# A change to a kernel

A Trainium2 kernel in raw Bass. Each change is traced through the code before it is run; then its result is given, and at the end why.

## The inputs

From the reference program:

~~~python
D_MODEL = 1024
BATCH = 1
SEQ = 256
DEPTH = 2
BLOCK = 128
EPS = 1e-6
NEG = -1e30
MLA_HEADS = 8
MLA_Q_RANK = 256
MLA_KV_RANK = 128
MLA_NOPE = 64
MLA_ROPE = 32
MLA_V = 64
MLA_WIDTH = MLA_HEADS * MLA_V
ROPE_THETA = 10000.0
SWA_HEADS = 8
SWA_KV_HEADS = 2
SWA_GROUP = SWA_HEADS // SWA_KV_HEADS
SWA_HEAD_DIM = 64
SWA_WINDOW = 128
SWA_WIDTH = SWA_HEADS * SWA_HEAD_DIM
SWA_KV_WIDTH = SWA_KV_HEADS * SWA_HEAD_DIM
DIFF_HEADS = 4
DIFF_HEAD_DIM = 64
DIFF_WIDTH = DIFF_HEADS * 2 * DIFF_HEAD_DIM
REL_BUCKETS = 32
REL_MAX_DIST = 128
REL_HEADS = SWA_HEADS + DIFF_HEADS
N_BRANCH = 3
IN_SPLITS = (MLA_Q_RANK, MLA_KV_RANK, MLA_ROPE, MLA_WIDTH,
             SWA_WIDTH, SWA_KV_WIDTH, SWA_KV_WIDTH, SWA_WIDTH,
             DIFF_WIDTH, DIFF_WIDTH, DIFF_WIDTH, DIFF_WIDTH,
             N_BRANCH * D_MODEL)
IN_COLS = sum(IN_SPLITS)
N_EVEN = (DEPTH + 1) // 2
N_ODD = DEPTH // 2
LRU_WIDTH = D_MODEL // 2
LRU_BLOCKS = 8
LRU_BLOCK = LRU_WIDTH // LRU_BLOCKS
TOP_K = 2
def setup_inputs(seed=0):
    out = dict(first_inputs(seed))
    for name, value in second_inputs(seed + 1).items():
        if name != "x":
            out[name + "_2"] = value
    return out
def setup_inputs(seed=0):
    import zlib
    import numpy as np
    out = dict(_drawn_inputs(seed))
    spreads = {}
    factors = {'g_q': 4.65,
     'sink': 8.0,
     'norm_mix_2': 2.936,
     'norm_ffn_2': 2.77,
     'norm_final_2': 8.11,
     'ev_ga_b_2': 8.0,
     'ev_gx_b_2': 8.0,
     'ev_f_b_2': 15.131,
     'od_gate_b_2': 5.156,
     'od_head_norm_2': 4.667}
    for name, (base, spread) in spreads.items():
        noise = np.random.default_rng([zlib.crc32(name.encode()), seed]).standard_normal(out[name].shape)
        drawn = base * np.exp(spread * noise) if base else spread * noise
        out[name] = __import__('jax').numpy.asarray(drawn.astype(out[name].dtype))
    for name, factor in factors.items():
        out[name] = (out[name] * factor).astype(out[name].dtype)
    return out
~~~

## The kernel

This version passes the check below. Parts that the changes do not touch are left out, as marked.

~~~python
from contextlib import ExitStack
import numpy as np
import concourse.bass as bass
from concourse import mybir
F32 = mybir.dt.float32
F32R = mybir.dt.float32r
I32 = mybir.dt.int32
U32 = mybir.dt.uint32
ALU = mybir.AluOpType
ACT = mybir.ActivationFunctionType
AX_X = mybir.AxisListType.X
P = 128
EPS = 1e-6
NEG = -1e30
HEAD = 64
ROPE = 32
def lam_init(layer):
    return 0.8 - 0.6 * float(np.exp(-0.3 * layer))
def shape_constants(S):
# ... lines 20 to 28 left out
    inv = np.float32(10000.0) ** (-np.arange(0, ROPE, 2, dtype=np.float32) / np.float32(ROPE))
# ... lines 30 to 32 left out
    for j in range(P):
        if j % ROPE < ROPE // 2:
            rot[j + ROPE // 2, j] = -1.0
        else:
            rot[j - ROPE // 2, j] = 1.0
# ... lines 38 to 47 left out
    before = (j < i)
# ... lines 49 to 53 left out
class Ticks:
    def __init__(self, known):
        self.known, self.counts = known, {}
    def tick(self, sem, *step, by=1):
        self.counts[sem.name] = self.counts.get(sem.name, 0) + by
        self.counts[(sem.name, *step)] = self.counts[sem.name]
        return by
    def when(self, sem, *step):
        return self.known.get((sem.name, *step), 1)
def two_blocks(nc, A, C, out, known):
    _, S, D = A["x"].shape
# ... lines 65 to 70 left out
    tick, when = ticks.tick, ticks.when
# ... lines 72 to 82 left out
    def sem(name):
        return ctx.enter_context(nc.semaphore(name))
# ... lines 85 to 146 left out
    before, iota = mean[256], mean[128]
    flat = place(3 * KD * S)
    gates = split(flat, 24, S)
    lines = flat[:, 0:512]
    onehot_sb, window_sb = flat[0:32, 5248:5760], None
    table = place(12, 384)
# ... lines 153 to 156 left out
    krope = place(S)
    qn, qr, kn = place(4, S), place(2, S), place(4, S)
    va = place(NT, 512)
    o = {"a": z["a"], "b": z["b"], "c": kn}
# ... lines 161 to 170 left out
    def q_full(i):
        return qn[:, i] if i < 4 else qr[:, i - 4] if i < 6 else gates[:, 12 + i]
    def k_full(i):
        return kn[:, i] if i < 4 else gates[:, 16 + i]
# ... lines 175 to 258 left out
    lines_out, table_in = sem("lines_out"), sem("table_in")
    slot_loaded = [sem(f"slot_loaded{i}") for i in range(RING)]
    consts_set, rows_ready = sem("consts_set"), sem("rows_ready")
    psum_ready = sem("psum_ready")
    act_step, dve_step, ada_step = sem("act_step"), sem("dve_step"), sem("ada_step")
    weighted_step = sem("weighted_step")
    x_ready, h_ready, sq_ready, rstd_ready = sem("x_ready"), sem("h_ready"), sem("sq_ready"), sem("rstd_ready")
    upper_ready, lower_ready = sem("upper_ready"), sem("lower_ready")
    h_upper_ready, h_split = sem("h_upper_ready"), sem("h_split")
    left_hi_ready, left_ready = sem("left_hi_ready"), sem("left_ready")
    piece_hi_ready, piece_ready = sem("piece_hi_ready"), sem("piece_ready")
    lame_ready, root_ready = sem("lame_ready"), sem("root_ready")
# ... lines 271 to 277 stand in the diff
    stat_ready, probT_ready, o_ready = sem("stat_ready"), sem("probT_ready"), sem("o_ready")
    oc_ready, y_ready, yo_ready = sem("oc_ready"), sem("y_ready"), sem("yo_ready")
    lru_act, lru_dve, lru_pool = sem("lru_act"), sem("lru_dve"), sem("lru_pool")
    flog_spread, clog_sum, clog_rows = sem("flog_spread"), sem("clog_sum"), sem("clog_rows")
    clog_ready, hidden_ready, silu_ready = sem("clog_ready"), sem("hidden_ready"), sem("silu_ready")
    gla_act, gla_dve, gstate_ready = sem("gla_act"), sem("gla_dve"), sem("gstate_ready")
    gscore_ready, go_ready = sem("gscore_ready"), sem("go_ready")
    route_ready, route_act = sem("route_ready"), sem("route_act")
    tok_ready, loaded_norm = sem("tok_ready"), sem("loaded_norm")
    pos_ready = sem("pos_ready")
    item_products, item_scalar, item_vector = sem("item_products"), sem("item_scalar"), sem("item_vector")
    expert_loaded = [sem(f"expert_loaded{i}") for i in range(ERING)]
# ... lines 290 to 319 left out
    for l in range(L):
# ... lines 321 to 328 left out
        for key, a, b in edges:
            if key in ("qb", "zb"):
                for i in range(2):
                    src = cols("w_in", l, a, b)
                    item((key + "1" * i, l), None, (KD, 256), lambda tile: [
                        (tile[:, :, P * j + HEAD * g:P * j + HEAD * g + HEAD],
                         src[:, :, HEAD * (4 * g + 2 * i + j):HEAD * (4 * g + 2 * i + j) + HEAD])
# ... lines 336 to 338 left out
            elif key == "ckv":
                src = cols("w_in", l, a, b)
                item((key, l), None, (KD, 256), lambda tile: [(tile[:, :, 0:P], src[:, :, 0:P])] + [
                    (tile[:, :, P + ROPE * j:P + ROPE * j + ROPE], src[:, :, P:P + ROPE]) for j in range(4)])
            else:
                item((key, l), cols("w_in", l, a, b))
            if key == "qb":
                uq = cols("w_uq", l, 0, 768).rearrange("p k (h d) -> p k h d", d=HEAD + ROPE)
                item(("uq", l), None, (2, 768), lambda tile: [
                    (tile[:, k, a_:b_].rearrange("p (h d) -> p h d", h=8), uq[:, k, :, c_:d_])
                    for k in range(2) for a_, b_, c_, d_ in ((0, 512, 0, HEAD), (512, 768, HEAD, HEAD + ROPE))])
                ukv = A["w_ukv"][l].rearrange("p (h d) -> p h d", d=2 * HEAD)
                item(("ukv", l), None, (2, 512), lambda tile: [
                    (tile[:, j].rearrange("p (h d) -> p h d", h=8), ukv[:, :, HEAD * j:HEAD * j + HEAD])
# ... lines 353 to 360 left out
        for b, name in (("a", "w_o_mla"), ("b", "w_o_swa"), ("c", "w_o_diff")):
            for i in range(2):
                if b == "b":
                    rows_ = A[name][l].rearrange("(g k d) n -> g d k n", g=2, d=HEAD)[:, :, :, 512 * i:512 * i + 512]
                    item(("wo" + b, l, i), None, (4, 512), lambda tile: [
                        (tile[HEAD * g:HEAD * g + HEAD], rows_[g]) for g in range(2)])
# ... lines 367 to 426 left out
    def psum(eng, *key):
        eng.wait_ge(psum_ready, when(psum_ready, *key))
        return bank[known.get(("bank", *key), 0)]
# ... lines 430 to 444 left out
    SCALE = {"a": float(HEAD + ROPE) ** -0.5, "b": HEAD ** -0.5, "c": HEAD ** -0.5, "f": HEAD ** -0.5}
    def value_cols(b, i):
        if b == "c":
            return 128, i // 2, 0
        return (HEAD, i // 2, HEAD * (i % 2)) if b == "a" else (HEAD, i % 4, HEAD * (i // 4))
# ... lines 450 to 464 left out
    def after(q):
        steps = [("y", 0)] * (q == 1)
        for n in range(NBLK):
            if q == nth[3, n, 1] + 2:
                steps += [("add", 0)] * (n == 0) + [("hid", n)] + [("gateT", 0)] * (n == 1) + [("pick", 0)] * (n == 2)
            if n + 1 < NBLK and q == nth[1, n + 1, 1] + 2:
                steps += [("hT", n)]
        if q == NH - 1:
            steps += [("xe", 0), ("hT", NBLK - 1), ("xe", 1)]
        return steps
    def span(sem):
# ... lines 476 to 483 stand in the diff
        order = {"gemm": [0, 1, 2, 3], "attn": [4, 5, 6, 7], "acc": [4, 5, 6, 7]}
        turn = {"gemm": 0, "attn": 0}
        busy = {}
        def claim(group, key, freed_by, *step):
            n = order[group][turn[group] % 4]
            turn[group] += 1
            if n in busy:
                pe.wait_ge(busy[n][0], busy[n][1])
            busy[n] = (freed_by, when(freed_by, *step))
            ticks.counts[("bank", *key)] = n
            return bank[n]
# ... lines 495 to 500 left out
        def chunk(key, group, freed_by, step, K, left, right, cols=S, rows=P, base=0, fresh=None):
            b = claim(group, key, freed_by, *step)
            for k in range(K):
                if fresh:
                    pe.wait_ge(h_ready, when(h_ready, *fresh, k))
                m = nc.tensor.matmul(b[base:base + rows, 0:cols], left(k), right(k), start=(k == 0), stop=(k == K - 1))
            m.then_inc(psum_ready, wrote(*key))
            return b
# ... lines 509 to 525 left out
        def spread(key, first, n, freed_by, *step):
            pe.wait_ge(rstd_ready, when(rstd_ready, *key))
            b = claim("gemm", ("r", *key, first), freed_by, *step)
            for t in range(n):
                m = nc.tensor.matmul(b[:, P * t:P * t + P], rtok[:, first + t:first + t + 1].broadcast_to([P, P]), ident,
# ... lines 531 to 565 left out
                        upper_used[first[tile] + j] = ticks.counts["psum_ready"]
# ... lines 567 to 612 left out
        pe.wait_ge(ident_in, when(ident_in, "all"))
# ... lines 614 to 620 left out
        pe.wait_ge(loaded_rows, when(loaded_rows, "all"))
        b = claim("gemm", ("vecs",), vecs_ready, "all")
# ... lines 623 to 629 left out
        for a in range(2):
            w = take("ada", 0, 2 * ADA_MATMUL + a)
            for j in range(2):
                for k in range(KD):
                    m = nc.tensor.matmul(b[:, 2 * a + j:2 * a + j + 1], w[:, k, P * j:P * j + P],
                                         c_act[:, k:k + 1], start=(k == 0), stop=(k == KD - 1))
        m.then_inc(psum_ready, wrote("mod", 0, ADA_MATMUL))
        for a in range(2):
            release("ada", 0, 2 * ADA_MATMUL + a)
        def scores(u):
            br, l, i, _ = u
# ... lines 641 to 646 stand in the diff
                pe.wait_ge(kb_cleared, when(kb_cleared, l))
            else:
                pe.wait_ge(kc_halves, when(kc_halves, l))
            for t in range(NT):
                s = b[:, S * t:S * t + S]
                tok = slice(P * t, P * t + P)
                if br == "a":
                    m = nc.tensor.matmul(s, q_full(i)[0:HEAD + ROPE, tok], k_full(i)[0:HEAD + ROPE], start=True, stop=True)
                elif br == "b":
                    m = nc.tensor.matmul(s, qb[:, i % 4, tok], kb_half(i // 4), start=True, stop=True)
                else:
# ... lines 658 to 685 left out
        def run_units(us, between, behind):
            for n in range(len(us) + 2):
                if n < len(us):
                    scores(us[n])
                    between(n)
                else:
                    behind(n - len(us))
                if 0 < n <= len(us) and us[n - 1][3]:
                    turn_probs(us[n - 1])
                if n > 1 and us[n - 2][3]:
                    values(us[n - 2])
        wo_slot = {}
        def branch_out(br, l, c):
# ... lines 699 to 703 left out
            chunk(("wo" + br, l, c), "gemm", y_ready, (br, l, c), 4,
# ... lines 705 to 707 left out
        def modulation(l, i):
            b = claim("gemm", ("mod", l, i), modsum_ready, l, i)
            sums = ada_sum(l, i)
            pe.wait_ge(ada_ready, when(ada_ready, l, i))
            for a in range(2):
                for j in range(2):
                    m = nc.tensor.matmul(b[:, 2 * a + j:2 * a + j + 1], sums[:, a, P * j:P * j + P], ones_sb[:, 0:1],
                                         start=True, stop=True)
            m.then_inc(psum_ready, wrote("mod", l, i))
        for l in range(L):
            if l == 0:
                for i in range(3):
                    modulation(0, i)
# ... lines 721 to 726 left out
            if l == 0:
                pe.wait_ge(loaded_bias, when(loaded_bias, "all"))
                b = claim("gemm", ("lines",), const_ready, "lines")
                nc.tensor.matmul(b[0:12, :], rel_bias_sb, onehot_sb, start=True, stop=True)\
                    .then_inc(psum_ready, wrote("lines"))
            project((("ckv", l, 0), proj_ready, (("ckv", l), 0)))
            project((("kr", l), proj_ready, (("ckv", l), 1)))
            if l == 0:
# ... lines 735 to 737 left out
                nc.tensor.matmul(b[:, 0:2 * L], ones_sb[0:HEAD, 0:P], lamp[0:HEAD, :], start=True, stop=True)\
# ... lines 739 to 748 left out
            pe.wait_ge(loaded_tables, when(loaded_tables, "all"))
            chunk(("rotk", l), "gemm", rope_ready, ("k", l), 1, lambda k: rot, lambda k: krope)
            w = take("uq", l)
            pe.wait_ge(cn_ready, when(cn_ready, "q", l, 1))
            for m_ in range(4):
                chunk(("qn", l, m_), "gemm", proj_ready, ("qn", l, m_), 2,
                      lambda k: w[:, k, P * m_:P * m_ + P], lambda k: cq[:, k])
            for m_ in range(2):
                chunk(("qr", l, m_), "gemm", proj_ready, ("qr", l, m_), 2,
                      lambda k: w[:, k, 512 + P * m_:512 + P * m_ + P], lambda k: cq[:, k])
            release("uq", l)
            for m_ in range(2):
                pe.wait_ge(proj_ready, when(proj_ready, "qr", l, m_))
                chunk(("rotq", l, m_), "gemm", rope_ready, ("q", l, 4 * m_ + 3), 1, lambda k: rot, lambda k: qrope[:, m_])
# ... lines 763 to 769 stand in the diff
                nc.tensor.matmul(b, cq[:, 2, P * t:P * t + P], w[:, 1], start=True, stop=True)\
                    .then_inc(psum_ready, wrote("va", l, t))
            release("ukv", l)
            project((("kb", l, 0), proj_ready, (("kvb", l), 0)))
            project((("vbt", l), proj_ready, (("kvb", l), 1)))
            for name in ("zb", "qc", "kc", "vc", "zc"):
                for j in range(2):
                    if name == "vc":
                        project_tokens(("vc" + "1" * j, l), ("vc", l, j), proj_ready)
                        continue
                    for n in range(2):
                        project(((name, l, 2 * j + n), z_ready if name[0] == "z" else proj_ready,
# ... lines 782 to 788 left out
                if l == 0 and name in ("zb", "qc", "kc"):
                    modulation(*{"zb": (0, 4), "qc": (0, 5), "kc": (1, 0)}[name])
            def gate_share(n):
                project((("gcols", l, n), tanh_ready, (("gcols", l, n // 2), n % 2)))
                if (l, n) in SLOW_SUMS:
                    modulation(*SLOW_SUMS[l, n])
# ... lines 795 to 800 left out
            if l == 0:
                modulation(1, 1)
# ... lines 803 to 831 left out
        pe.wait_ge(flog_spread, when(flog_spread, "all"))
        chunk(("flog",), "gemm", clog_ready, ("flog",), KD, lambda k: flogw[:, k], lambda k: h[:, k],
# ... lines 834 to 841 left out
        pe.wait_ge(loaded_block2, when(loaded_block2, "all"))
        for g in range(2):
            for c in range(4):
                if g == 0:
                    pe.wait_ge(lru_dve, when(lru_dve, "conv", c))
                chunk(("lru", g, c), "gemm", lru_act, ("gate", g, c), 1, lambda k: lru_w[:, g, c], lambda k: xc[:, c])
# ... lines 848 to 863 left out
        def fox_values(i):
            c, row = i // 2, HEAD * (i % 2)
            if row == 0:
                fox_out[0] = claim("gemm", ("o", "f", c), left_ready, "mixed", 4 + c)
            b = fox_out[0][row:row + HEAD]
# ... lines 869 to 871 left out
            v = [vf[:, t, HEAD * i:HEAD * i + HEAD] for t in range(NT)]
# ... lines 873 to 889 left out
        pe.wait_ge(clog_rows, when(clog_rows, "all"))
# ... lines 891 to 952 left out
        chunk(("lr",), "gemm", proj_ready, ("lr",), KD, lambda k: w[:, k], lambda k: h[:, k], rows=16, fresh=("mix", 1))
        release("lr")
        for name in ("gq", "gk"):
            for c in range(4):
                project_piece((name + "1" * (c // 2),), c % 2, (name, c), proj_ready,
                              fresh=("mix", 1) if (name, c) == ("gq", 0) else None)
                if (name, c) == ("gq", 0):
                    pe.wait_ge(proj_ready, when(proj_ready, "lr"))
                    pe.wait_ge(loaded_gla, when(loaded_gla, "all"))
                    for d in range(4):
                        chunk(("glog", d), "gemm", gla_act, ("glog", d), 1, lambda k: w2lr[0:16, P * d:P * d + P],
# ... lines 964 to 1069 left out
        pe.wait_ge(loaded_moe, when(loaded_moe, "all"))
        pe.wait_ge(route_ready, when(route_ready, "chosen"))
        b = claim("gemm", ("pos",), pos_ready, "all")
# ... lines 1073 to 1101 left out
        m.then_inc(item_products, tick(item_products, by=max(span(item_products), 1)))
# ... lines 1103 to 1175 left out
    def _(act):
        def fetch(s, dst, src, **how):
            act.dma_start(dst, src, **how).then_inc(s, tick(s, by=16))
# ... lines 1179 to 1181 left out
        ticks.counts[("loaded_rows", "all")] = ticks.counts["loaded_rows"]
        act.wait_ge(consts_set, when(consts_set, "eps"))
        act.wait_ge(vecs_ready, when(vecs_ready, "all"))
        nc.scalar.activation(c_t, vec("c", 0, 8), ACT.Tanh, scale=0.5).then_inc(act_step, tick(act_step, "c"))
        def modulation(l, i):
            b = psum(act, "mod", l, i)
            if l > 0:
                act.wait_ge(mod_ready, when(mod_ready, "mod", l - 1))
            nc.scalar.activation(modsum[:, 4 * i:4 * i + 4], b[:, 0:4], ACT.Copy)\
                .then_inc(modsum_ready, tick(modsum_ready, l, i))
# ... lines 1192 to 1204 left out
        def piece_upper(n):
# ... lines 1206 to 1212 left out
            nc.scalar.activation(piece_tiles(n, *src.shape[1:])[0], src, ACT.Copy)\
                .then_inc(piece_hi_ready, tick(piece_hi_ready, n))
        def form_upper(n):
# ... lines 1216 to 1221 left out
            nc.scalar.activation(split(upper[:, n % PIECES], KD, P), upper_source(n)[0], ACT.Copy)\
# ... lines 1223 to 1225 left out
        def left_upper(key, k, src, *ready):
            act.wait_ge(*ready)
            nc.scalar.activation(left_hi[:, k], src, ACT.Copy).then_inc(left_hi_ready, tick(left_hi_ready, *key, k))
        def pair_uppers(key):
            for c in range(0, KD, 2):
                act.wait_ge(h_ready, when(h_ready, *key, c + 1))
                nc.scalar.activation(left_hi[:, c:c + 2], h[:, c:c + 2], ACT.Copy)\
# ... lines 1233 to 1241 left out
        def copy_out(key, dst, n=S):
            b = psum(act, *key)
            nc.scalar.activation(dst, b[0:dst.shape[0], 0:n], ACT.Copy).then_inc(proj_ready, tick(proj_ready, *key))
# ... lines 1245 to 1261 left out
        def turned_out(u):
# ... lines 1263 to 1267 left out
            nc.scalar.activation(probsT[:, n % 2].rearrange("p a b -> p (a b)"), b, ACT.Copy)\
                .then_inc(probT_ready, tick(probT_ready, br, l, i))
        def squared_out(u):
            br, l, i, _ = u
            if br == "c":
# ... lines 1273 to 1275 left out
                nc.scalar.activation(o["c"][:, i // 2], b[:, 0:S], ACT.Copy)\
                    .then_inc(oc_ready, tick(oc_ready, "sq", l, i // 2))
        def run_units(us, between):
            for n in range(len(us) + 2):
                if n < len(us):
                    exps(us[n])
                    between(n)
                if 0 < n <= len(us) and us[n - 1][3]:
                    turned_out(us[n - 1])
                if n > 1 and us[n - 2][3]:
                    squared_out(us[n - 2])
        def gate_share(l, n):
            half_tanh(("gcols", l, n), gates[:, n])
            if n < 20:
                form_behind(("gcols", l, n // 2), n % 2)
            if (l, n) in SLOW_SUMS:
                modulation(*SLOW_SUMS[l, n])
        for l in range(L):
# ... lines 1294 to 1303 left out
            if l == 0:
# ... lines 1305 to 1307 left out
                for n, name in enumerate(("lam_q1", "lam_k1", "lam_q2", "lam_k2")):
                    fetch(loaded_bias, lamv[0:HEAD, n], A[name].rearrange("l d -> d l"),
                          allow_slow_non_contiguous=True)
                ticks.counts[("loaded_bias", "all")] = ticks.counts["loaded_bias"]
# ... lines 1312 to 1319 left out
                ticks.counts[("loaded_tables", "all")] = ticks.counts["loaded_tables"]
                modulation(0, ADA_MATMUL)
                for i in range(2):
                    modulation(0, i)
                for n in range(2):
                    form_upper(n)
                modulation(0, 2)
                for c in range(0, KD, 2):
                    act.wait_ge(h_ready, when(h_ready, "pre", l, c + 1))
                    nc.scalar.activation(h_hi(c, 2), h[:, c:c + 2], ACT.Copy)\
                        .then_inc(h_upper_ready, two(h_upper_ready, "pre", l, c))
                for n in range(2, PIECES):
                    form_upper(n)
            for c, key in enumerate((("cq", l, 0), ("cq", l, 1), ("ckv", l, 0))):
                b = psum(act, *key)
                name = ("q", l, c) if c < 2 else ("kv", l, 0)
                nc.scalar.activation(sq[:, c], b[:, 0:S], ACT.Square).then_inc(sq_ready, tick(sq_ready, *name))
                copy_out(key, cq[:, c])
                form_behind((key[0], l), key[2])
            copy_out(("kr", l), krope)
# ... lines 1340 to 1353 stand in the diff
                copy_out(("qb", l, c), qb[:, c])
            def two_heads(name, c, dst):
                b = psum(act, name, l, c)
                nc.scalar.activation(dst(2 * c)[0:HEAD], b[0:HEAD, 0:S], ACT.Copy)
                nc.scalar.activation(dst(2 * c + 1)[0:HEAD], b[HEAD:P, 0:S], ACT.Copy)\
                    .then_inc(proj_ready, tick(proj_ready, name, l, c))
            for c in range(4):
                two_heads("qn", c, q_full)
            form_behind(("qb", l), 0)
# ... lines 1363 to 1377 stand in the diff
            nc.scalar.activation(kb_half(0)[0:HEAD], b[0:HEAD, 0:S], ACT.Copy)
            nc.scalar.activation(kb_half(1)[HEAD:P], b[HEAD:P, 0:S], ACT.Copy)\
                .then_inc(proj_ready, tick(proj_ready, "kb", l, 0))
            form_behind(("kvb", l), 0)
            copy_out(("vbt", l), vbt)
            form_behind(("kvb", l), 1)
            for c in range(4):
                half_tanh(("zb", l, c), z["b"][:, c])
                form_behind(("zb" + "1" * (c // 2), l), c % 2)
                if c == 1:
# ... lines 1388 to 1396 stand in the diff
            for c in range(4):
                copy_out(("qc", l, c), qc[:, c])
                form_behind(("qc" + "1" * (c // 2), l), c % 2)
            if l == 0:
                modulation(0, 5)
            for c in range(4):
                copy_out(("kc", l, c), kc[:, c])
                form_behind(("kc" + "1" * (c // 2), l), c % 2)
            if l == 0:
                modulation(1, 0)
            for j in range(2):
                b = psum(act, "vc", l, j)
                nc.scalar.activation(vc[:, :, 256 * j:256 * j + 256], b.rearrange("p (t n) -> p t n", t=NT), ACT.Copy)\
# ... lines 1410 to 1415 stand in the diff
            run_units(units(l), lambda n: gate_share(l, n))
            if l == 0:
                modulation(1, 1)
            token_root("sub", l, n=8)
            for n in range(PIECES):
                form_upper(first["out", l, 0] + n)
            for c in range(KD):
                act.wait_ge(y_ready, when(y_ready, "sum", l, c))
                nc.scalar.activation(h_hi(c), h[:, c], ACT.Copy).then_inc(h_upper_ready, tick(h_upper_ready, "y", l, c))
            act.wait_ge(mod_ready, when(mod_ready, "gpost", l))
            for c in range(KD):
# ... lines 1427 to 1429 left out
                nc.scalar.activation(yo[:, c], b[:, 0:S], ACT.Copy, scale=gpost[:, c:c + 1])\
# ... lines 1431 to 1449 left out
        for g, name in enumerate(("ev_ga_w_2", "ev_gx_w_2")):
            for half in range(2):
                r = slice(HEAD * half, HEAD * half + HEAD)
                fetch(loaded_block2, lru_w[r, g, :, r], A[name][0].rearrange("(c a) i j -> a i c j", a=2)[half])
        ticks.counts[("loaded_block2", "all")] = ticks.counts["loaded_block2"]
        def rows_out(name, c, dst):
            b = psum(act, name, c)
            nc.scalar.activation(dst[0:HEAD, 0, c], b[0:HEAD, 0:S], ACT.Copy)
            nc.scalar.activation(dst[HEAD:P, 1, c], b[HEAD:P, 0:S], ACT.Copy)\
# ... lines 1459 to 1503 left out
        def fox_turned(i):
# ... lines 1505 to 1507 left out
            nc.scalar.activation(probsT[:, i % 2].rearrange("p a b -> p (a b)")[:, 0:3 * P], b[:, 0:3 * P], ACT.Copy)\
# ... lines 1509 to 1512 left out
        def fox_v(j):
            b = psum(act, "vf", j)
            nc.scalar.activation(vf[:, :, 256 * j:256 * j + 256], b.rearrange("p (t n) -> p t n", t=NT), ACT.Copy)\
# ... lines 1516 to 1553 left out
        ticks.counts[("loaded_gla", "all")] = ticks.counts["loaded_gla"]
# ... lines 1555 to 1559 left out
        def values_out(j):
            b = psum(act, "gv", j)
            nc.scalar.activation(gv[:, :, 256 * j:256 * j + 256], b.rearrange("p (t n) -> p t n", t=NT), ACT.Copy)\
# ... lines 1563 to 1594 left out
        def keys_out(p):
            b = psum(act, "kst", p)
            nc.scalar.activation(kstate_t[:, 2 * p:2 * p + 2].rearrange("p a b c -> p (a b c)"), b, ACT.Copy)\
# ... lines 1598 to 1601 left out
        def head_out(hd):
            b = psum(act, "go", hd)
            m = nc.scalar.activation(sq[:, 2 * hd:2 * hd + 2].rearrange("p a b -> p (a b)"), b, ACT.Square)
            for e in range(2):
                by = tick(sq_ready, "gla", hd, e)
            m.then_inc(sq_ready, 2)
            nc.scalar.activation(go[:, 2 * hd:2 * hd + 2].rearrange("p a b -> p (a b)"), b, ACT.Copy)\
# ... lines 1609 to 1630 left out
        ticks.counts[("loaded_moe", "all")] = ticks.counts["loaded_moe"]
        b = psum(act, "logits")
        nc.scalar.activation(logit_rows, b[0:NE, 0:S], ACT.Copy).then_inc(route_act, tick(route_act, "logits"))
        act.wait_ge(route_ready, when(route_ready, "diff"))
        nc.scalar.activation(route[:, 8:10, 1:2], route[:, 8:10, 0:1], ACT.Exp).then_inc(route_act, tick(route_act, "exp"))
        for name, dst in (("h", h_tok), ("x", acc)):
            for t in range(NT):
                for g in range(2):
                    b = psum(act, name + "tok", t, g)
                    nc.scalar.activation(dst[:, t, 512 * g:512 * g + 512], b, ACT.Copy)\
                        .then_inc(tok_ready, tick(tok_ready, name, t, g))
        GB = (7, 2)
        nc.scalar.activation(slot_gate, eps, ACT.Copy, scale=0.0)\
            .then_inc(item_scalar, tick(item_scalar, by=max(span(item_scalar), 1)))
# ... lines 1645 to 1647 left out
        def copy_results(sem, wait, *step):
            act.wait_ge(*wait)
            for n in range(2):
                nc.scalar.activation(y_hi[:, 512 * n:512 * n + 512], bank[4 + n], ACT.Copy, scale=slot_gate)\
                    .then_inc(sem, tick(sem, *step, n))
        with act.Fori(0, count) as i:
            for q, (w, blk, half) in enumerate(halves):
# ... lines 1655 to 1657 left out
                nc.scalar.activation(w_hi[q % 3], ring_slot(q), ACT.Copy)\
                    .then_inc(item_scalar, tick(item_scalar, "hi", q))
                for step, n in after(q):
# ... lines 1661 to 1667 left out
                    elif step == "hT":
                        act.wait_ge(item_products, at(item_products, i, "turned", n))
                        nc.scalar.activation(hT_hi.rearrange("p a b -> p (a b)"), bank[6], ACT.Copy)\
                            .then_inc(item_scalar, tick(item_scalar, "hT", n))
                    elif step == "gateT":
                        act.wait_ge(item_products, at(item_products, i, "gateT"))
                        nc.scalar.activation(gate_sink, bank[7][:, 0:S], ACT.Copy, accum_out=slot_gate)\
                            .then_inc(item_scalar, tick(item_scalar, "gateT"))
                    elif step == "xe":
                        act.wait_ge(item_products, at(item_products, i, "gather", n))
                        nc.scalar.activation(xe_hi[:, 4 * n:4 * n + 4].rearrange("p a b -> p (a b)"), bank[GB[n]],
                                             ACT.Copy).then_inc(item_scalar, tick(item_scalar, "xe", n))
# ... lines 1680 to 1689 left out
    def _(dve):
        V = nc.vector
# ... lines 1692 to 1728 left out
        def modulation(l, i):
            for k in range(KD):
                modulation_step(l, i, k)
# ... lines 1732 to 1737 left out
        V.tensor_copy(vecs[:, 0:NA + NB], b[:, 0:NA + NB]).then_inc(vecs_ready, tick(vecs_ready, "all"))
        dve.wait_ge(act_step, when(act_step, "c"))
        dve.wait_ge(vecs_ready, when(vecs_ready, "all"))
# ... lines 1741 to 1743 left out
        modulation(0, 0)
        def bias_lines():
            dve.wait_ge(loaded_bias, when(loaded_bias, "all"))
            for l in range(L):
                for j in range(2):
                    V.tensor_tensor(lamp[0:HEAD, 2 * l + j:2 * l + j + 1], lamv[0:HEAD, 2 * j, l:l + 1],
                                    lamv[0:HEAD, 2 * j + 1, l:l + 1], ALU.mult)\
                        .then_inc(const_ready, tick(const_ready, "lamp"))
            b = psum(dve, "lines")
            V.tensor_tensor(lines[0:12, :], b[0:12, :], window_sb, ALU.add)\
                .then_inc(const_ready, tick(const_ready, "lines"))
# ... lines 1755 to 1772 left out
        def twice(r):
            return r.unsqueeze(1).broadcast_to([P, 2, S])
# ... lines 1775 to 1793 left out
        def stats(u):
# ... lines 1795 to 1798 left out
            if br != "a":
                if l == 0:
                    dve.wait_ge(table_in, when(table_in, "all"))
                for t in range(NT):
                    bias = table[:, i if br == "b" else 8 + i // 2, P * (1 - t):P * (1 - t) + S]
# ... lines 1804 to 1812 left out
        def normalise(u):
            br, l, i, last = u
            n = unit_no[br, l, i]
            dve.wait_ge(exp_ready, when(exp_ready, "exp", br, l, i))
            d = den[:, n % 4]
            if br == "b":
                link(V.tensor_tensor(d, d, esink[:, n % 4], ALU.add))
            link(V.reciprocal(rden[:, n % 4], d))
            p, r = probs[:, n % 4], rden[:, n % 4]
            if br == "c" and last:
                link(V.tensor_scalar(scl[:, n % 4], r, nlam[:, l:l + 1], None, ALU.mult))
                for t in range(NT):
                    m = V.scalar_tensor_tensor(p[:, t], p[:, t], scl[:, n % 4, t:t + 1], probs[:, (n - 1) % 4, t],
                                               ALU.mult, ALU.add)
            else:
                for t in range(NT):
                    m = V.tensor_scalar(p[:, t], p[:, t], r[:, t:t + 1], None, ALU.mult)
            if last:
                m.then_inc(prob_ready, tick(prob_ready, br, l, i))
            else:
                link(m)
        def output(u):
            br, l, i, _ = u
            if br == "c":
                return
            width, c, row = value_cols(br, i)
            b = psum(dve, "o", br, l, i)
            r = slice(row, row + width)
            V.scalar_tensor_tensor(o[br][r, c], b[r, 0:S], 0.5, z[br][r, c], ALU.mult, ALU.mult)\
# ... lines 1842 to 1851 stand in the diff
                    modulation_step(*step)
                if n > 1 and us[n - 2][3]:
                    output(us[n - 2])
        def decay_rates():
            dve.wait_ge(lru_act, when(lru_act, "lam"))
            link(V.tensor_scalar(lru_s, lru_p, 2.0, None, ALU.add))
            link(V.reciprocal(lru_s, lru_s))
            link(V.tensor_tensor(lru_s, lru_s, lru_p, ALU.mult))
            link(V.tensor_tensor(lru_p, lru_s, lru_s, ALU.mult))
            link(V.memset(nsp, 1.0 / 17.0))
            for n in range(15, 0, -2):
                link(V.tensor_tensor(nsp, nsp, lru_p, ALU.mult))
# ... lines 1864 to 1886 left out
        for l in range(L):
            if l == 0:
# ... lines 1889 to 1892 left out
                modulation(l, 1)
                modulation(l, 2)
# ... lines 1895 to 1905 left out
                dve.wait_ge(loaded_tables, when(loaded_tables, "all"))
# ... lines 1907 to 1926 left out
                lower((("qb" + "1" * (c // 2), l), c % 2))
            if l == 0:
                V.scalar_tensor_tensor(lru_p, vec("ev_lambda_2", 0, 4), -1.0, vec("ev_lambda_2", 0, 4), ALU.mult, ALU.max)\
                    .then_inc(lru_dve, tick(lru_dve, "lam_abs"))
                V.tensor_scalar(halfb[:, 0:4], vec("ev_ga_b_2", 0, 4), 0.5, None, ALU.mult)
                V.tensor_scalar(halfb[:, 4:8], vec("ev_gx_b_2", 0, 4), 0.5, None, ALU.mult)
            r = inverse_root("q", l, slot=1)
            dve.wait_ge(proj_ready, when(proj_ready, "ckv", l, 0))
            for c in range(2):
                V.scalar_tensor_tensor(cq[:, c], cq[:, c], vec("g_q", 2 * l + c), r, ALU.mult, ALU.mult)\
                    .then_inc(cn_ready, tick(cn_ready, "q", l, c))
# ... lines 1938 to 1943 stand in the diff
                link(V.tensor_tensor(dst, dst, cos, ALU.mult))
                V.tensor_tensor(dst, dst, tmp[:, 0], ALU.add).then_inc(rope_ready, tick(rope_ready, *name))
                dve.wait_ge(rope_ready, when(rope_ready, *name))
            rotate(("rotk", l), krope, "k", l)
            if l == 0:
                lambdas()
            lower((("kvb", l), 0))
            for c in range(2):
                b = psum(dve, "rotq", l, c)
                V.tensor_tensor(tmp[:, 0], b[:, 0:S], sin, ALU.mult)
                link(V.tensor_tensor(qrope[:, c], qrope[:, c], cos, ALU.mult))
                for j in range(4):
                    r = slice(ROPE * j, ROPE * j + ROPE)
# ... lines 1957 to 1969 stand in the diff
            V.memset(kb_half(1)[0:HEAD], 0.0).then_inc(kb_cleared, tick(kb_cleared, l))
            for c in range(4):
                gate("zb", z["b"][:, c], l, c)
                lower((("qc" + "1" * (c // 2), l), c % 2))
                two_steps(0, 5, c)
            if l == 1:
                decay_rates()
            for c in range(4):
                lower((("kc" + "1" * (c // 2), l), c % 2))
                two_steps(1, 0, c)
            lower(*both("vc", l), *both("vc1", l))
# ... lines 1981 to 1989 left out
            def branch_in(br, c):
                b = psum(dve, "wo" + br, l, c)
                dst = h[:, c] if br == "a" else tmp[:, c % 2]
                V.scalar_tensor_tensor(dst, gates[:, KD * "abc".index(br) + c], 1.0, b[:, 0:S], ALU.add, ALU.mult)\
# ... lines 1994 to 2103 left out
        V.tensor_tensor_scan(clog, rstd[:, 1], tmp[:, 1], 0.0, ALU.mult, ALU.add)\
            .then_inc(clog_sum, tick(clog_sum, "all"))
# ... lines 2106 to 2202 left out
        dve.wait_ge(loaded_gla, when(loaded_gla, "all"))
# ... lines 2204 to 2219 left out
        def mask_scores(p):
            b = psum(dve, "gs", p)
            V.tensor_tensor(gscore[:, 2 * p:2 * p + 2].rearrange("p a b c -> p (a b) c"),
                            b.rearrange("p (a c) -> p a c", a=4), chunkmask.unsqueeze(1).broadcast_to([P, 4, P]), ALU.mult)\
# ... lines 2224 to 2316 left out
        dve.wait_ge(loaded_moe, when(loaded_moe, "all"))
# ... lines 2318 to 2322 left out
        V.tensor_scalar(second, b[:, 16:24], float(P), None, ALU.is_gt)\
            .then_inc(pos_ready, tick(pos_ready, "all"))
        dve.wait_ge(pos_ready, when(pos_ready, "all"))
# ... lines 2326 to 2334 left out
        for t in range(NT):
            m = V.scalar_tensor_tensor(part[:, :, t], item_pos[:, t, 0:NE].unsqueeze(1).broadcast_to(each), float(-P),
# ... lines 2337 to 2341 left out
        for t in range(NT):
            m = V.tensor_tensor(part[:, :, t], item_gate[:, t, 0:NE].unsqueeze(1).broadcast_to(each), mine, ALU.mult)
# ... lines 2344 to 2347 left out
        link(V.tensor_tensor(number, iota8.unsqueeze(1).broadcast_to(each), mine, ALU.mult))
# ... lines 2349 to 2360 left out
        m.then_inc(item_vector, tick(item_vector, by=max(span(item_vector), 1)))
# ... lines 2362 to 2375 left out
        with dve.Fori(0, count) as i:
            for q, (w, blk, half) in enumerate(halves):
# ... lines 2378 to 2380 left out
                for step, n in after(q):
# ... lines 2382 to 2399 left out
                    elif step == "pick":
                        for t in range(NT):
                            V.tensor_scalar(pick_tok[:, t], iota, item_pos[:, t, bass.ds(i + 1, 1)], None, ALU.is_equal)
                        dve.wait_ge(item_products, at(item_products, i, "gateT"))
                        for t in range(NT):
                            m = V.tensor_scalar(gate_tok[:, t], iota, item_pos[:, t, bass.ds(i + 1, 1)],
                                                item_gate[:, t, bass.ds(i + 1, 1)], ALU.is_equal, ALU.mult)
# ... lines 2407 to 2414 left out
        ticks.counts[("item_vector", "end")] = ticks.counts["item_vector"]
        lower_results(last_vector, lambda n: (last_scalar, when(last_scalar, "y", n)))
        for r in range(4):
            dve.wait_ge(last_products, when(last_products, r))
            add(r, last_vector)
        dve.wait_ge(last_scalar, when(last_scalar, "root"))
        V.reciprocal(ssum, ssum).then_inc(last_vector, tick(last_vector, "rstd"))
        dve.wait_ge(last_vector, when(last_vector, "rstd"))
        dve.wait_ge(loaded_norm, when(loaded_norm))
        for t in range(NT):
            V.scalar_tensor_tensor(acc[:, t], acc[:, t], ssum[:, t:t + 1], norm_row, ALU.mult, ALU.mult)\
                .then_inc(last_vector, tick(last_vector, "out", t))
# ... lines 2427 to 2432 stand in the diff
            G.tensor_copy(kc_odd[HEAD:P], kc[HEAD:P]).then_inc(kc_moved, tick(kc_moved, l))
            G.memset(kc_odd[0:HEAD], 0.0)
            pool_engine.wait_ge(kc_moved, when(kc_moved, l))
            G.memset(kc[HEAD:P], 0.0).then_inc(kc_halves, tick(kc_halves, l))
        pool_engine.wait_ge(psum_ready, when(psum_ready, "ms", "sub", L - 1))
        n = where[("flog",)]
        pool_engine.wait_ge(slot_loaded[n % RING], loaded_at[n])
        G.tensor_copy(flogw.rearrange("p k (a b) -> p k a b", b=8),
                      stream[n][0].unsqueeze(2).broadcast_to([P, KD, P // 8, 8]))\
            .then_inc(flog_spread, tick(flog_spread, "all"))
        freed_at[n] = (flog_spread, ticks.counts["flog_spread"])
        pool_engine.wait_ge(psum_ready, when(psum_ready, "ms", "mix", 0))
        G.memset(lru_w, 0.0).then_inc(lru_pool, tick(lru_pool, "cleared"))
        pool_engine.wait_ge(proj_ready, when(proj_ready, "yr", 3))
        pool_engine.wait_ge(lru_dve, when(lru_dve, "conv", 3))
        for step in range(3):
# ... lines 2449 to 2455 left out
            pool_engine.wait_ge(lru_pool, ticks.counts["lru_pool"])
        pool_engine.wait_ge(clog_sum, when(clog_sum, "all"))
        for e in range(2):
            own = 64 - 64 * e
            for dst, r, scale in ((qf, own, 1.0 / SCALE["f"]), (kf, own + 32, -1.0 / SCALE["f"])):
                G.tensor_scalar(dst[r:r + 32, e], clog[r:r + 32].unsqueeze(1).broadcast_to([32, 4, S]), scale, None,
                                ALU.mult).then_inc(clog_rows, tick(clog_rows, "all"))
                pool_engine.wait_ge(clog_rows, ticks.counts["clog_rows"])
    @block.sync
    def _(sp):
        sp.dma_start(ident, C["ident"]).then_inc(ident_in, tick(ident_in, "all", by=16))
        sp.dma_start(xin, A["x"][0].rearrange("(t p) d -> p t d", p=P)).then_inc(x_in, tick(x_in, "x", by=16))
# ... lines 2468 to 2490 left out
        def expert(i):
            return sp.value_load(item_expert[0:1, bass.ds(i, 1)].bitcast(I32), min_val=0, max_val=NE - 1)
# ... lines 2493 to 2505 left out
        sp.dma_start(norm_row, A["norm_final_2"].partition_broadcast(P)).then_inc(loaded_norm, tick(loaded_norm, by=16))
        for t in range(NT):
            sp.wait_ge(last_vector, when(last_vector, "out", t))
            sp.dma_start(out[0, P * t:P * t + P, :], acc[:, t]).then_inc(stored, tick(stored, by=16))
# ... lines 2510 to 2518 left out
def kernel(**inputs):
# ... lines 2520 to 2524 left out
    for _ in range(3):
        nc = bacc.Bacc("TRN2", target_bir_lowering=False, num_devices=1)
        A = {n: nc.dram_tensor(f"in_{n}", a.shape, mybir.dt.from_np(a.dtype), kind="ExternalInput").ap()
             for n, a in arrays.items()}
        C = {n: nc.dram_tensor(f"const_{n}", a.shape, F32, kind="ExternalInput").ap() for n, a in constants.items()}
        out = nc.dram_tensor("out", arrays["x"].shape, F32, kind="ExternalOutput").ap()
# ... lines 2531 to 2534 left out
~~~

## The check

Each version is built for the chip and then run in the instruction-level simulator with its race detector on. The run must end, and the outputs must be finite and agree with the reference within bounds. A version can fail by a data race, a semaphore race, a deadlock, NaN or inf, wrong values, a read of memory that it has not written, or a refusal by the build. The simulator fills memory that was never written with NaN and refuses most reads of bytes that still belong to an earlier tile. The race detector takes semaphore waits and drains, with what follows from them, as order. Queue order serves between TensorE's matmuls and transposes, except in the row-tile case below; on another engine it does not order a compute instruction's write after an earlier compute instruction's read, whatever the distance. It also counts as data races, when nothing orders them, two engines on one PSUM bank and 32-partition quadrant, reads included; two matmuls from different row tiles of one tiling mode into one bank and quadrant; and two Pool instructions in which different Q7 cores both read or both write the same 16 partitions, the cores being counted from each operand's start partition. A wait on an engine's compute instruction covers its earlier compute instructions. Most reads of SBUF or PSUM bytes last written under another tensor's name are refused, padding included.

## Change 1, to the kernel above

~~~diff
--- before.py
+++ after.py
@@ -271,7 +271,7 @@
     vecs_ready, mod_ready, const_ready = sem("vecs_ready"), sem("mod_ready"), sem("const_ready")
     ada_ready, modsum_ready = sem("ada_ready"), sem("modsum_ready")
     proj_ready, kb_cleared = sem("proj_ready"), sem("kb_cleared")
-    kc_moved, kc_halves = sem("kc_moved"), sem("kc_halves")
+    kc_moved, kc_halves, kn_ready = sem("kc_moved"), sem("kc_halves"), sem("kn_ready")
     tanh_ready = sem("tanh_ready")
     z_ready, cn_ready, rope_ready = sem("z_ready"), sem("cn_ready"), sem("rope_ready")
     scored, exp_ready, prob_ready = sem("scored"), sem("exp_ready"), sem("prob_ready")
@@ -476,8 +476,7 @@
         return when(sem, "end") - when(sem, "begin") if known else 0
     def at(sem, i, *step, items=0):
         return i * span(sem) + (when(sem, *step) + items * span(sem))
-    SKEW = 2 * S + 1
-    scratch = nc.dram_tensor("scratch", (12, P * SKEW), F32, kind="Internal").ap()
+    scratch = nc.dram_tensor("scratch", (12, 512), F32, kind="Internal").ap()
     block = ctx.enter_context(nc.Block())
     @block.tensor
     def _(pe):
@@ -641,6 +640,7 @@
             b = claim("attn", ("s", br, l, i), *((exp_ready, "exp", br, l, i) if br == "a" else (scored, br, l, i)))
             if br == "a":
                 pe.wait_ge(rope_ready, when(rope_ready, "q", l, i))
+                pe.wait_ge(kn_ready, when(kn_ready, l, 3))
                 pe.wait_ge(proj_ready, when(proj_ready, "krows", l))
             elif br == "b":
                 pe.wait_ge(proj_ready, when(proj_ready, "kb", l, 0))
@@ -763,7 +763,7 @@
             w = take("ukv", l)
             pe.wait_ge(cn_ready, when(cn_ready, "kv", l, 0))
             for m_ in range(4):
-                chunk(("kn", l, m_), "gemm", proj_ready, ("kn", l, m_), 1,
+                chunk(("kn", l, m_), "gemm", kn_ready, (l, m_), 1,
                       lambda k: w[:, 0, P * m_:P * m_ + P], lambda k: cq[:, 2])
             for t in range(NT):
                 b = claim("gemm", ("va", l, t), proj_ready, "va", l, t)
@@ -1340,14 +1340,14 @@
             form_behind(("ckv", l), 1)
             if l == 0:
                 act.wait_ge(const_ready, when(const_ready, "lines"))
-                act.dma_start(scratch.rearrange("i (p n) -> i p n", n=SKEW)[:, :, 0:2 * S],
-                              lines[0:12].unsqueeze(1).broadcast_to([12, P, 2 * S]))\
-                    .then_inc(lines_out, tick(lines_out, "all", by=16))
+                act.dma_start(scratch, lines[0:12, :]).then_inc(lines_out, tick(lines_out, "all", by=16))
                 b = psum(act, "lams")
                 nc.scalar.activation(lame, b[:, 0:2 * L], ACT.Exp).then_inc(lame_ready, tick(lame_ready, "lame"))
             for c in range(4):
                 half_tanh(("za", l, c), z["a"][:, c])
                 form_behind(("za" + "1" * (c // 2), l), c % 2)
+            if l == 0:
+                act.wait_ge(lines_out, when(lines_out, "all"))
             root("q", l, slot=1)
             root("kv", l, slot=2)
             for c in range(4):
@@ -1363,15 +1363,8 @@
             for c in range(2):
                 copy_out(("qr", l, c), qrope[:, c])
             form_behind(("qb", l), 1)
-            for c in range(4):
-                two_heads("kn", c, k_full)
             for t in range(NT):
                 copy_out(("va", l, t), va[:, t], n=512)
-            act.wait_ge(rope_ready, when(rope_ready, "k", l))
-            every = krope[HEAD:HEAD + ROPE].unsqueeze(1).broadcast_to([ROPE, 4, S])
-            nc.scalar.activation(kn[HEAD:HEAD + ROPE], every, ACT.Copy)
-            nc.scalar.activation(gates[HEAD:HEAD + ROPE, 20:24], every, ACT.Copy)\
-                .then_inc(proj_ready, tick(proj_ready, "krows", l))
             for n in range(2):
                 form_behind(("qb1", l), n)
             b = psum(act, "kb", l, 0)
@@ -1388,9 +1381,6 @@
                     copy_out(("vb", l), vb.rearrange("p a b -> p (a b)"))
             if l == 0:
                 modulation(0, 4)
-                act.wait_ge(lines_out, when(lines_out, "all"))
-                skewed = bass.AP(tensor=scratch.tensor, offset=P - 1, ap=[[SKEW - 1, P], [P * SKEW, 12], [1, 384]])
-                act.dma_start(table, skewed).then_inc(table_in, tick(table_in, "all", by=16))
                 act.wait_ge(lru_dve, when(lru_dve, "lam_abs"))
                 nc.scalar.activation(lru_p, lru_p, ACT.Exp, scale=-1.0).then_inc(lru_act, tick(lru_act, "lam"))
             act.wait_ge(rope_ready, when(rope_ready, "q", l, 7))
@@ -1410,6 +1400,11 @@
                     .then_inc(proj_ready, tick(proj_ready, "vc", l, j))
                 for n in range(2):
                     form_behind(("vc" + "1" * j, l), n)
+            act.wait_ge(rope_ready, when(rope_ready, "k", l))
+            every = krope[HEAD:HEAD + ROPE].unsqueeze(1).broadcast_to([ROPE, 4, S])
+            nc.scalar.activation(kn[HEAD:HEAD + ROPE], every, ACT.Copy)
+            nc.scalar.activation(gates[HEAD:HEAD + ROPE, 20:24], every, ACT.Copy)\
+                .then_inc(proj_ready, tick(proj_ready, "krows", l))
             for c in range(4):
                 half_tanh(("zc", l, c), z["c"][:, c])
                 form_behind(("zc" + "1" * (c // 2), l), c % 2)
@@ -1842,10 +1837,10 @@
                 .then_inc(o_ready, tick(o_ready, br, l, i))
         def run_units(us):
             for n in range(len(us) + 2):
+                if 0 < n <= len(us):
+                    normalise(us[n - 1])
                 if n < len(us):
                     stats(us[n])
-                if 0 < n <= len(us):
-                    normalise(us[n - 1])
                 if 0 < n <= 20:
                     lower((("gcols", us[0][1], (n + 3) // 2), (n + 3) % 2))
                 for step in SLOW_STEPS.get((us[0][1], n), ()):
@@ -1938,6 +1933,8 @@
             r = inverse_root("kv", l, slot=2)
             V.scalar_tensor_tensor(cq[:, 2], cq[:, 2], vec("g_kv", l), r, ALU.mult, ALU.mult)\
                 .then_inc(cn_ready, tick(cn_ready, "kv", l, 0))
+            if l == 0:
+                modulation(0, 4)
             def rotate(key, dst, *name):
                 b = psum(dve, *key)
                 V.tensor_tensor(tmp[:, 0], b[:, 0:S], sin, ALU.mult)
@@ -1957,13 +1954,16 @@
                     V.tensor_tensor(q_full(4 * c + j)[HEAD:HEAD + ROPE], qrope[r, c], tmp[r, 0], ALU.add)\
                         .then_inc(rope_ready, tick(rope_ready, "q", l, 4 * c + j))
                 dve.wait_ge(rope_ready, when(rope_ready, "q", l, 4 * c + 3))
+            for c in range(4):
+                b = psum(dve, "kn", l, c)
+                V.tensor_copy(k_full(2 * c)[0:HEAD], b[0:HEAD, 0:S])
+                V.tensor_copy(k_full(2 * c + 1)[0:HEAD], b[HEAD:P, 0:S]).then_inc(kn_ready, tick(kn_ready, l, c))
             def two_steps(lu, i, c):
                 if l == 0:
                     for k in (2 * c, 2 * c + 1):
                         modulation_step(lu, i, k)
             lower((("kvb", l), 1))
             for c in range(4):
-                two_steps(0, 4, c)
                 lower((("zb" + "1" * (c // 2), l), c % 2))
             dve.wait_ge(proj_ready, when(proj_ready, "va", l, NT - 1))
             V.memset(kb_half(0)[HEAD:P], 0.0)
@@ -2427,6 +2427,10 @@
     @block.gpsimd
     def _(pool_engine):
         G = nc.gpsimd
+        pool_engine.wait_ge(lines_out, when(lines_out, "all"))
+        for p in range(P):
+            row = bass.AP(tensor=scratch.tensor, offset=P - 1 - p, ap=[[12 * 512, 1], [512, 12], [1, 384]])
+            pool_engine.dma_start(table[p:p + 1], row).then_inc(table_in, tick(table_in, "all", by=16))
         for l in range(L):
             pool_engine.wait_ge(psum_ready, when(psum_ready, "o", "a", l, 7))
             pool_engine.wait_ge(proj_ready, when(proj_ready, "kc", l, 3))
~~~

### Trace

1. Hunks in order.
- Semaphores: `kn_ready` is added.
- DRAM `scratch` shrinks from (12, P*513) to (12, 512).
- `scores`, branch a: a wait on `kn_ready` (l, 3) is added.
- PE `kn` chunks: the bank is freed by `kn_ready` (l, m_).
- ACT after `kr`: one plain DMA `lines` → `scratch`; after the za loop, an ACT wait on `lines_out`.
- ACT: the four `two_heads("kn", ...)` go, and the `krows` block moves after `vc`.
- ACT: the skewed `table` DMA goes.
- DVE `run_units`: `normalise(n-1)` now precedes `stats(n)`.
- DVE: `modulation(0, 4)` runs whole after the kv norm; `two_steps(0, 4, c)` goes.
- DVE: four pairs of `tensor_copy` evacuate `kn`.
- Pool: 128 row DMAs fill `table`.

2. Table values. Old element: offset 127 + p*512 + i*P*513 + x. Copy p of row i starts at i*P*513 + p*513, so the column read is 127 - p + x. New element: offset 127 - p, plus i*512 + x, so again `lines[i, 127-p+x]`. For p=0 columns run 127..510; for p=64, 63..446; for p=127, 0..383. The highest flat index is 127 + 11*512 + 383 = 6142, below 6144. The values agree and nothing is out of bounds.

3. Is `scratch` written before it is read? ACT waits `const_ready` "lines", then issues the DMA with `lines_out` by 16. Pool does `wait_ge(lines_out, when(lines_out, "all"))`, which is 16 once the rebuilt counts are known. The Trainium skill's DMA page says that only the full 16 means all data landed, so a full wait separates write and read.

4. Does `table_in` count correctly? Each of 128 DMAs adds 16 under the same key "all", and the last tick leaves 2048. DVE's `dve.wait_ge(table_in, when(table_in, "all"))` therefore waits for 2048, the grand total. That page warns about a wait that a later DMA's early increments can satisfy; here no later DMA exists, and 2048 is unreachable until all 128 have fully landed. Each row has 12 runs of 384 contiguous words, legal for a Pool-issued copy.

5. Can the earlier `table` write strike live bytes? `table` has its own `place(12, 384)`. `window_sb` is set in part on left-out lines, so it might be a view there. Its visible reader is `V.tensor_tensor(lines[0:12, :], b[0:12, :], window_sb, ALU.add)`, which increments `const_ready` "lines". ACT waits for that before `lines_out`, and Pool waits for `lines_out`. That reader is ordered. Other aliases on lines 153-156 cannot be judged.

6. Are `lines` bytes protected during the DMA? `lines` is `flat[:, 0:512]`, i.e. gates 0 and 1. Their next visible writer is ACT's `half_tanh(("gcols", l, n), gates[:, n])` for n=0 and 1, well after the new `act.wait_ge(lines_out, ...)`. The moved wait is earlier than before, so it still covers this.

7. `kn` evacuation on DVE. For c=0 the copies write `k_full(0)[0:64]` and `k_full(1)[0:64]` from PSUM partitions 0-63 and 64-127; c=2 writes gates 20 and 21; c=3 gates 22 and 23. VectorE may read PSUM, and each copy has one input, so the two-SBUF-input quadrant hazard does not arise. `psum(dve, "kn", l, c)` waits for the product. The increment sits on the second copy and covers the first. The next claimant of the bank waits `kn_ready` (l, m_), so no PE write meets the DVE read.

8. Does onehot collide? `onehot_sb` is columns 5248:5760, partitions 0-31, overlapping gates 20 to 22. Its reader is the "lines" matmul. DVE waited for that product in `bias_lines` before reaching the `kn` copies, so the read is finished.

9. Do the branch-a scores see all of K? Formerly `krows` came after `kn` on ACT, so one wait covered both. Now rows 0-63 are DVE's and rows 64-95 are ACT's. `scores` waits `kn_ready` (l, 3) for the first and `krows` for the second. The partitions are disjoint, so the two engines do not overwrite each other. `krows` itself waits `rope_ready` "k". Both halves are complete.

10. Layer 1 reuse. `o["c"]` is `kn`. In layer 0 its visible PE consumer is the output product, issued before layer 1's `kn` chunk. DVE's wait for layer 1's `kn` product covers that PE read and the layer 0 scores. Could an earlier DVE read of gates 20-23 in `branch_in` race with the new DVE write, since queue order gives no write-after-read? PE's `kn` chunk waits `cn_ready` "kv", l=1, incremented by a DVE instruction later than those reads; DVE then waits for the product. A semaphore chain closes it. Later `half_tanh` writes to gates 20-23 follow scores and a gcols product, so they come after the K reads as well.

11. `krope` in layer 1 is rewritten by ACT `copy_out`. The layer 0 `krows` read is signalled to PE, which waits it in `scores`, and the layer 1 `kr` product comes later on PE. That closes the moved read.

12. Does the `kn` path deadlock? PE issues qn 0-3, qr 0-1, rotq 0-1, kn 0-3, va 0-1 over four gemm banks. kn2 reuses rotq0's bank and needs `rope_ready` q 3; DVE provides it before any `kn` copy. va0 reuses kn0's bank and needs `kn_ready` (l, 0). DVE copies `kn` before `lower(kvb, 1)` and before its wait on va, so va0 can start. ACT finishes qr before va, so rotq is not held. No cycle appears here.

13. Can early `modulation(0, 4)` block? It sits before `rotate(("rotk", l), ...)`. While DVE waits there, rotk's bank stays claimed, and four claims later, at qn3, PE waits `rope_ready` "k", so `uq` stays unreleased. The ada pieces must reach the ring with `uq` and later items still held. The stream positions of those items and the value of RING are on left-out lines. The order of modulations, (0,2), (0,4), (0,5), is unchanged. This remains a risk without evidence of a cycle.

14. `run_units`: at n=0 DVE does stats(0); at n=1 it does normalise(0), then stats(1); at n=len only normalise. normalise(n-1) needs exp(n-1), which ACT performs from stats(n-1), already issued. ACT's exps(n) waits for stats(n), which needs only PE's scores(n), issued before `turn_probs(n-1)`. No loop forms, and the ring of four `den` and `probs` slots is used with one less unit in flight.

15. Removed waits: `kn` ticks leave `proj_ready`, but its remaining keys are recounted by the rebuild. The visible consumer that relied on them, `scores`, has its replacement.

16. Forecast: the riskiest new access is the DVE write and PE read of `k_full`, closed by `pe.wait_ge(kn_ready, when(kn_ready, l, 3))`. The table path reproduces the same values behind full waits. The residual doubt is a ring deadlock from the early modulation, which no printed line establishes. A pass is forecast.

Verdict before the run: it passes the check (chance of passing: 80 in 100).

### Result

The version passed the check. It also gave the right result on a Trainium2 chip.

## Why change 1 passed

A near version failed with a data race:

~~~text
RaceCondition: Single-core race (core 0)
WRITE(pool) without proper synchronization with prior op READ(pool) that updates lines_out to 16, but this WRITE only waited on lines_out >= 0. The prior op is SDMA packets on HWDGE queue of Activation (qActDynamicHW) engines 0,1,2,3,4,5,6,7,8,9,10,11 (#33 on engine 0).
Prior Instruction I-9560 : ACT DMACopy wait:S[const_ready]>=5 out=[dt.float32@scratch_set:[[512, 12], [1, 512]]] in=[dt.float32@pool_set:[[28672, 12], [1, 512]]] queue=qActDynamicHW mode=Copy oob_is_err=True cce_op=AluOpType.bypass single_packet=False ant_dge_precooked=True  update:S[lines_out]+=16
[cut]
~~~

From that version to this one:

~~~diff
--- before.py
+++ after.py
@@ -1347,4 +1347,6 @@
                 half_tanh(("za", l, c), z["a"][:, c])
                 form_behind(("za" + "1" * (c // 2), l), c % 2)
+            if l == 0:
+                act.wait_ge(lines_out, when(lines_out, "all"))
             root("q", l, slot=1)
             root("kv", l, slot=2)
~~~

The easiest break is the DMA that copies the bias lines to DRAM. `act.dma_start(scratch, lines[0:12, :])` reads `lines`, which is `flat[:, 0:512]`, the first two of the 24 gate tiles. ACT later writes those tiles in `half_tanh(("gcols", l, n), gates[:, n])` for n = 0 and 1.

Before the change, ACT waited on `lines_out` just before it issued the skewed `table` DMA. The change moves that DMA to Pool, and Pool's own wait does not hold ACT. What keeps ACT right is the new pair `if l == 0:` / `act.wait_ge(lines_out, when(lines_out, "all"))` before `root("q", l, slot=1)`.

The near version differs only in lacking those two lines. Its message names the ACT DMACopy from `pool_set` to `scratch_set`, 12 by 512, as the prior read, and a write that "only waited on lines_out >= 0". The part printed here does not name the writer; `half_tanh` into gate 0 or 1 is likely.

The deciding rule is that issuing a DMA does not order its engine's later compute after it; a wait for its full completion count does. The message fits this, and the Trainium skill's DMA page says only the full 16 means all data landed. The simulator pass and the separate chip run both gave correct results.

The trace in hindsight. Step 6 decided it: it found that `lines` aliases gates 0 and 1 and named the moved ACT wait. Step 16 ranks `k_full` as riskiest instead, but the near run shows that the ACT wait on `lines_out` is needed; it does not test the `kn_ready` wait.

Step 14 is false where it says stats(n) "needs only PE's scores(n)": for branches other than a in layer 0, `stats` also waits on `table_in`, whose total is 128 × 16 = 2048. Pool issues those DMAs before its other work, so no loop follows.

Step 5 left aliases of `table` open, step 13 the ring positions, and step 14 partly rested on unprinted `exps`. The pass settles that none fails in the check.

To carry over. When a DMA that carried a semaphore wait moves to another engine, check whether that wait also protected the old engine's later writes to the bytes an earlier DMA reads, and keep a wait there for the full count.
